# A change to a kernel

A Trainium2 kernel in raw Bass. Each change is traced through the code before it is run; then its result is given, and at the end why.

## The inputs

From the reference program:

~~~python
D_MODEL = 1024
BATCH = 1
SEQ = 256
DEPTH = 2
CHUNK = 64
N_A_LAYERS = DEPTH // 2
N_B_LAYERS = DEPTH - N_A_LAYERS
M_HEADS = 4
M_QK_DIM = D_MODEL // (2 * M_HEADS)
M_V_DIM = D_MODEL // M_HEADS
M_QK_WIDTH = M_HEADS * M_QK_DIM
M_V_WIDTH = M_HEADS * M_V_DIM
M_IN_WIDTH = 2 * M_QK_WIDTH + 2 * M_V_WIDTH + 2 * M_HEADS
GATE_SOFTCAP = 15.0
MH_NORM_EPS = 1e-6
A_HEADS = 16
A_KV_HEADS = 4
A_HEAD_DIM = D_MODEL // A_HEADS
A_GROUP = A_HEADS // A_KV_HEADS
A_KV_WIDTH = A_KV_HEADS * A_HEAD_DIM
WINDOW = 128
WINDOW_CHUNKS = WINDOW // CHUNK
ROPE_THETA = 10000.0
N_EXPERTS = 16
N_GROUPS = 4
EXPERTS_PER_GROUP = N_EXPERTS // N_GROUPS
TOP_K = 2
D_FF_EXPERT = D_MODEL // 2
DN_ALPHA = (2.0 * DEPTH) ** 0.25
DN_BETA = (8.0 * DEPTH) ** -0.25
LN_EPS = 1e-5
kernel_name = 'yoco_mlstm_swa_sink_grouped_moe_deepnorm'
~~~

The reference program's inputs, by name, type and shape:

~~~text
x: float32 [1, 256, 1024]
w_in_a: float32 [1, 1024, 3080]
b_gates_a: float32 [1, 8]
mh_norm_a: float32 [1, 1024]
w_out_a: float32 [1, 1024, 1024]
w_kv_shared: float32 [1024, 512]
w_q_b: float32 [1, 1024, 1024]
sinks_b: float32 [1, 16]
w_out_b: float32 [1, 1024, 1024]
w_router: float32 [1024, 16]
b_router: float32 [16]
w_gu: float32 [2, 16, 1024, 1024]
w_down: float32 [2, 16, 512, 1024]
ln_g: float32 [2, 2, 1024]
ln_b: float32 [2, 2, 1024]
~~~

## The kernel

This version passes the check below. Parts that the changes do not touch are left out, as marked.

~~~python
import concourse.bass as bass
from concourse import mybir
from contextlib import ExitStack
F32 = mybir.dt.float32
I32 = mybir.dt.int32
BF16 = mybir.dt.bfloat16
ACT = mybir.ActivationFunctionType
ALU = mybir.AluOpType
AX_X = mybir.AxisListType.X
SEQ, D = 256, 1024
P = 128
NT = SEQ // P
KC = D // P
HALF = 512
M_HEADS, M_V = 4, 256
M_QK = 128
QK_W, V_W = M_HEADS * M_QK, M_HEADS * M_V
A_HEADS, A_KV, DH, CHUNK = 16, 4, 64, 64
PAIRS = A_HEADS // 2
KV_W = A_KV * DH
EXPERTS, GROUPS, FF = 16, 4, 512
PER_GROUP = EXPERTS // GROUPS
FC = FF // P
SLOTS = 64
USED = 64
GW = 32 + M_HEADS
START = 2
U = 4
TURNS = EXPERTS // U
ALPHA = 4.0 ** 0.25
CAP = 15.0
LN_EPS, MH_EPS = 1e-5, 1e-6
LOW = -1.0e30
NG, ND = 4, 2
G_MIX = [0, 20]
G_EXP = [4, 22]
D_EXP = [0, 17]
D_KV = 16
def build(nc, x, w_in_a, b_gates_a, mh_norm_a, w_out_a, w_kv_shared, w_q_b, sinks_b, w_out_b,
          w_router, b_router, w_gu, w_down, ln_g, ln_b, rope, out):
    ctx = ExitStack()
    with ctx:
        def sb(name, shape, dt=F32):
            return ctx.enter_context(nc.sbuf_tensor(name, shape, dt))
        def sem(name):
            return ctx.enter_context(nc.semaphore(name))
        big = [sb(f"big{n}", [P, KC, D]) for n in range(NG)]
        small = [sb(f"small{n}", [P, FC, D]) for n in range(ND)]
        ident = sb("ident", [P, P])
# ... lines 50 to 52 left out
        rank16 = sb("rank16", [P, EXPERTS])
        rank4 = rank16[:, EXPERTS - GROUPS:EXPERTS]
        rows3 = sb("rows3", [64 + 9, D], BF16)
        row_pick = sb("row_pick", [64 + 9, 9], BF16)
        alpha_i = sb("alpha_i", [P, P])
        h = sb("h", [P, NT, D])
        hT = sb("hT", [P, KC, SEQ])
        bufA = sb("bufA", [P, 2048])
        bufB = sb("bufB", [P, 2048])
        bufC = sb("bufC", [P, 1536])
        v_shift = sb("v_shift", [P, NT, KV_W])
        w_rt = sb("w_rt", [P, KC, EXPERTS])
        b_rt = sb("b_rt", [P, EXPERTS])
# ... lines 66 to 68 left out
        st = sb("st", [P, 160])
# ... lines 70 to 90 left out
        act_g = [bufC[:, 768 + n * 256:768 + (n + 1) * 256] for n in range(2)]
        back = v_shift[:, 0, :]
        heT = bufC[:, 1280:1536]
        spill_w = hT[:, 0:4, :].rearrange("p k n -> p (k n)")
        r_logit = st[:, 0:32]
        r_prob = st[:, 32:64].rearrange("p (t e) -> p t e", t=NT)
        r_sel = st[:, 64:96].rearrange("p (t e) -> p t e", t=NT)
        r_a = st[:, 96:128].rearrange("p (t e) -> p t e", t=NT)
        r_s = st[:, 128:160]
        lgT = bufC[0:EXPERTS, 0:SEQ]
        ro = bufC[:, 1280:1376].rearrange("p (a n) -> p a n", a=3)
        oh1 = ro[:, 0, :].rearrange("p (t e) -> p t e", t=NT)
        oh2 = ro[:, 1, :].rearrange("p (t e) -> p t e", t=NT)
        oh = ro[:, 2, :].rearrange("p (t e) -> p t e", t=NT)
        pos = sb("pos", [P, EXPERTS, NT])
        gate = sb("gate", [P, EXPERTS, NT])
        extra_f = sb("extra_f", [P, 4])
        extra = sb("extra", [P, 1], I32)
        ln = st[:, 0:40].rearrange("p (t n) -> p t n", t=NT)
        pb = [ctx.enter_context(nc.psum_tensor(f"pb{n}", [P, HALF], F32)) for n in range(8)]
        big_in = [[sem(f"big_in{n}_{q}") for q in range(4)] for n in range(NG)]
        small_in = [[sem(f"small_in{n}_{q}") for q in range(2)] for n in range(ND)]
        x_in = [sem(f"x_in{t}") for t in range(NT)]
        gates_w_in, params_in = sem("gates_w_in"), sem("params_in")
# ... lines 115 to 118 left out
        hT_dve, hT_act = sem("hT_dve"), sem("hT_act")
# ... lines 120 to 123 left out
        small_T, small_sb = sem("small_T"), sem("small_sb")
        m_bcast, s_done = sem("m_bcast"), sem("s_done")
        w_arg, w_exp, w_masked, p_ready = sem("w_arg"), sem("w_exp"), sem("w_masked"), sem("p_ready")
        o_done, o_sb, mh_bcast = sem("o_done"), sem("o_sb"), sem("mh_bcast")
        den_done, den_inv = sem("den_done"), sem("den_inv")
        num_done, sq_done, hn_ready = sem("num_done"), sem("sq_done"), sem("hn_ready")
        a2d, d2a = sem("a2d"), sem("d2a")
        mix_done = sem("mix_done")
        ln_rows, ln_std_in, ln_std, ln_ready = sem("ln_rows"), sem("ln_std_in"), sem("ln_std"), sem("ln_ready")
        lgT_done, lgT_sb = sem("lgT_done"), sem("lgT_sb")
        logits, rt_exp_in, rt_exp, chosen, placed, lists = (
            sem("logits"), sem("rt_exp_in"), sem("rt_exp"), sem("chosen"), sem("placed"), sem("lists"))
        pick_ready, pickg_ready = sem("pick_ready"), sem("pickg_ready")
        x_got, x_sb = sem("x_got"), sem("x_sb")
        first_gu = sem("first_gu")
        gu_done, silu_done, he_ready = sem("gu_done"), sem("silu_done"), sem("he_ready")
        heT_done, heT_sb, back_sb = sem("heT_done"), sem("heT_sb"), sem("back_sb")
        mh_used, num_sb, std_ready, rms_in, rms_std, gated = (
            sem("mh_used"), sem("num_sb"), sem("std_ready"), sem("rms_in"), sem("rms_std"), sem("gated"))
# ... lines 143 to 154 left out
        dch, ach = sem("dch"), sem("ach")
        stored = sem("stored")
        block = ctx.enter_context(nc.Block())
        def big_at(n):
            return big[n % NG], big_in[n % NG], n // NG + 1
        def small_at(n):
            return small[n % ND], small_in[n % ND], n // ND + 1
        SCB = [[[0, 1], [4, 5]], [[2, 3], [6, 7]]]
        SC_ORDER = [(t, par, jj) for t in range(NT) for jj in range(2) for par in range(2)]
        @block.sync
        def _(sp):
            def load_big(n, src):
                buf, sems, _ = big_at(n)
                v = src.rearrange("(k p) n -> p k n", p=P)
                for q in range(4):
                    sp.dma_start(buf[:, 2 * q:2 * q + 2, :], v[:, 2 * q:2 * q + 2, :]).then_inc(sems[q], 16)
            def load_small(n, src):
                buf, sems, _ = small_at(n)
                v = src.rearrange("(k p) n -> p k n", p=P)
                for q in range(2):
                    sp.dma_start(buf[:, 2 * q:2 * q + 2, :], v[:, 2 * q:2 * q + 2, :]).then_inc(sems[q], 16)
# ... lines 176 to 185 left out
            for l in range(2):
                G0, D0 = G_EXP[l], D_EXP[l]
                DONE = START + EXPERTS * l
                def load_gu(e, ring=None):
                    load_big(G0 + (e if ring is None else ring), w_gu[l, bass.ds(e, 1)].rearrange("a k n -> (a k) n"))
                def load_dn(e, ring=None):
                    load_small(D0 + (e if ring is None else ring), w_down[l, bass.ds(e, 1)].rearrange("a k n -> (a k) n"))
                if l == 0:
# ... lines 194 to 223 left out
                def next_gu(e, i=0):
                    sp.wait_ge(gu_done, i * U + (DONE + e - 3))
                    load_gu(i * U + e, e)
                def next_dn(e, i=0):
                    sp.wait_ge(y_done, i * U + (DONE + e - 1))
                    load_dn(i * U + e, e)
# ... lines 230 to 262 left out
            for t in range(NT):
                for c in range(2):
                    sp.wait_ge(ln_ready, 2 * (3 * NT + t) + c + 1)
                    sp.dma_start(out[0, t * P:(t + 1) * P, c * HALF:(c + 1) * HALF],
                                 h[:, t, c * HALF:(c + 1) * HALF]).then_inc(stored, 16)
            sp.wait_ge(stored, 16 * 2 * NT)
        NCONST = 6 + (USED < SLOTS)
        @block.gpsimd
        def _(pool):
            nc.gpsimd.memset(ones[:, :], 1.0).then_inc(consts, 1)
            nc.gpsimd.memset(ident[:, :], 0.0).then_inc(consts, 1)
            pool.wait_ge(consts, 2)
            nc.gpsimd.affine_select(out=ident[:, :], in_=ident[:, :], compare_op=ALU.not_equal, fill=1.0, base=0,
# ... lines 276 to 278 left out
            nc.gpsimd.iota(slot_no[:, :], pattern=[[1, SLOTS]], base=0, channel_multiplier=0,
                           allow_small_or_imprecise_dtypes=True).then_inc(consts, 1)
            nc.gpsimd.iota(rank16[:, :], pattern=[[-1, EXPERTS]], base=EXPERTS, channel_multiplier=0,
                           allow_small_or_imprecise_dtypes=True).then_inc(consts, 1)
# ... lines 283 to 295 left out
            for n in range(3):
# ... lines 297 to 299 left out
                if n < 2:
                    nc.gpsimd.tensor_tensor(rows[n + 1], rows[n], part, ALU.subtract).then_inc(rows_part, 1)
                    pool.wait_ge(rows_part, 8 + 2 * n)
            pool.sem_inc(rows_ready, 1)
# ... lines 304 to 315 left out
        def _(pe):
            mm = nc.tensor.matmul
            def wait_big(n, q, i=0):
                _, sems, fill = big_at(n)
                pe.wait_ge(sems[q], i * 16 + 16 * fill)
            def turn(src, n, t, j, bank0):
                for kk in range(4):
                    k = 4 * j + kk
                    last = nc.tensor.transpose(pb[bank0 + 2 * t + j][:, kk * P:(kk + 1) * P],
                                               src[:, t, k * P:(k + 1) * P], ident[:, :])
                last.then_inc(turned, 1)
            def stay_awake(bank, n):
                for _ in range(n):
                    mm(pb[bank][:, :], ident[:, :], ident[:, 0:1].to_broadcast([P, HALF]), start=True, stop=True)
            def turn_h(n, ln_no, t, bank0):
                for j in range(2):
                    pe.wait_ge(ln_ready, 2 * (NT * ln_no + t) + j + 1)
                    turn(h, n, t, j, bank0)
            def wait_hT(n, t):
                pe.wait_ge(hT_act, 3 * n + t + 2)
                if t:
                    pe.wait_ge(hT_dve, n + 1)
            def project(n, t, c, bank, done, between={}):
                w = big_at(n)[0]
                for k in range(KC):
                    if k in between:
                        between[k]()
                    if t == 0 and c == 0 and k % 2 == 0:
                        wait_big(n, k // 2)
                    last = mm(pb[bank][:, :], hT[:, k, t * P:(t + 1) * P], w[:, k, c * HALF:(c + 1) * HALF],
                              start=k == 0, stop=k == KC - 1)
                last.then_inc(done, 1)
            def bcast_row(bank, row, c):
                return mm(pb[bank][:, :], row_pick[:, row:row + 1].to_broadcast([64 + 9, P]),
                          rows3[:, c * HALF:(c + 1) * HALF], start=True, stop=True)
            def ln_bcast(l, which, g0, b0):
                r = 2 * l + which
                for c in range(2):
                    bcast_row(g0 + c, r, c)
                    last = bcast_row(b0 + c, 4 + r, c)
                last.then_inc(ln_rows, 1)
# ... lines 357 to 435 left out
            ln_bcast(0, 0, 4, 6)
            wait_hT(1, 1)
            project(3, 1, 0, 2, mix_done)
            turn_h(2, 0, 0, 0)
            project(3, 1, 1, 3, mix_done)
            PAIRS_E = EXPERTS // 2
            def moe(l):
                for t in range(NT):
                    if t:
                        stay_awake(1, 3)
                        turn_h(2 + 2 * l, 2 * l, t, 0)
                    wait_hT(2 + 2 * l, t)
                    for k in range(KC):
                        last = mm(pb[2 * t][0:EXPERTS, 0:P], w_rt[:, k, :], hT[:, k, t * P:(t + 1) * P],
                                  start=k == 0, stop=k == KC - 1)
                    last.then_inc(lgT_done, 1)
                    if t:
                        for tt in range(NT):
                            pe.wait_ge(lgT_sb, NT * l + tt + 1)
                            last = nc.tensor.transpose(pb[1][:, tt * EXPERTS:(tt + 1) * EXPERTS],
                                                       lgT[:, tt * P:(tt + 1) * P], ident[0:EXPERTS, 0:EXPERTS])
                last.then_inc(logits, 1)
                for _ in range(2):
                    for t in range(NT):
                        for c in range(2):
                            mm(pb[4 + 2 * t + c][:, :], alpha_i[:, :], h[:, t, c * HALF:(c + 1) * HALF],
                               start=True, stop=False, skip_group_check=True)
                pe.wait_ge(chosen, l + 1)
                mm(pb[1][:, 0:16], tri[:, :], oh[:, 0, :], start=True, stop=True)
                mm(pb[1][:, 16:32], ones[:, 0:1].to_broadcast([P, P]), oh[:, 0, :], start=True, stop=False)
                mm(pb[1][:, 16:32], tri[:, :], oh[:, 1, :], start=False, stop=True)
                mm(pb[1][:, 32:48], ones[:, 0:1].to_broadcast([P, P]), oh[:, 0, :], start=True, stop=False)
                mm(pb[1][:, 32:48], ones[:, 0:1].to_broadcast([P, P]), oh[:, 1, :], start=False, stop=True).then_inc(placed, 1)
                def gather(m, P0, ks, bank=1):
                    for k in ks:
                        if k == 0:
                            pe.wait_ge(pick_ready, P0 + (m + 1))
                        if k % 4 == 0 and bank == 1:
                            pe.wait_ge(x_sb, (P0 + m) * 2 + (k // 4 - START))
                        for t in range(NT):
                            last = mm(pb[bank][:, (k % 4) * P:(k % 4 + 1) * P], h[:, t, k * P:(k + 1) * P],
                                      pick[m % 2][:, t, :, :].rearrange("p e s -> p (e s)"),
                                      start=t == 0, stop=t == NT - 1)
                        if k % 4 == 3:
                            last.then_inc(x_got, 1)
                def gate_up(u, i, E0, P0, parts=False):
                    n = G_EXP[l] + u
                    w = big_at(n)[0]
# ... lines 484 to 528 left out
                def scatter(m, E0, P0, last_one):
                    pe.wait_ge(y_sb, (E0 + 2 * m) * 2 + (4 - START))
                    pe.wait_ge(back_sb, P0 + (m + 1))
                    for t in range(NT):
                        for c in range(2):
                            ins = mm(pb[4 + 2 * t + c][:, :], back[:, t * P:(t + 1) * P],
                                     ye[:, c * HALF:(c + 1) * HALF], start=False, stop=last_one,
                                     skip_group_check=True)
                            if last_one:
                                ins.then_inc(mix_done, 1)
# ... lines 539 to 655 left out
            def turn_q(t):
                for jj in range(2):
                    pe.wait_ge(q_rotd, 2 * t + jj + 1)
                    if t:
                        pe.wait_ge(qT_sb, 4)
                    for n in range(4):
                        j = 4 * jj + n
                        last = nc.tensor.transpose(pb[6 + jj][:, n * P:(n + 1) * P], q_rot[t][:, j * P:(j + 1) * P],
                                                   ident[:, :])
                    last.then_inc(qT_done, 1)
# ... lines 666 to 681 left out
            def turn_probs(n0):
                for n in (n0, n0 + 1):
                    t, par, jj = SC_ORDER[n]
                    pe.wait_ge(pn_ready, n + 1)
                    for s in range(4):
                        last = nc.tensor.transpose(pb[SCB[t][par][jj]][:, s * P:(s + 1) * P],
                                                   prob[n % 2][:, s * P:(s + 1) * P], ident[:, :])
                    last.then_inc(pT_done, 1)
# ... lines 690 to 702 left out
            def first_scores():
                turn_q(0)
                pe.wait_ge(kT_sb, 2)
                score(0)
            def second_scores():
                turn_q(1)
                score(1)
# ... lines 710 to 727 left out
        def _(act):
            A = nc.scalar.activation
            n_ach = [0]
            def link(ins):
                n_ach[0] += 1
                ins.then_inc(ach, 1)
                act.wait_ge(ach, n_ach[0])
# ... lines 735 to 742 left out
            def take_hT(n, t, bank0):
                for j in range(t, 2):
                    act.wait_ge(turned, 4 * n + 2 * t + j + 1)
                    A(hT[:, 4 * j:4 * j + 4, t * P:(t + 1) * P],
                      pb[bank0 + 2 * t + j][:, :].rearrange("p (k n) -> p k n", k=4), ACT.Copy).then_inc(hT_act, 1)
            def ln_std_part(n, t):
                act.wait_ge(ln_std_in, NT * n + t + 1)
                A(ln[:, t, 15:16], ln[:, t, 14:15], ACT.Sqrt).then_inc(ln_std, 1)
# ... lines 751 to 754 left out
            act.dma_start(rows[0][8:9], mh_norm_a).then_inc(rows_in, 16)
            act.dma_start(w_rt[:, :, :], w_router.rearrange("(k p) n -> p k n", p=P)).then_inc(params_in, 16)
            act.dma_start(b_rt[:, :], b_router.rearrange("(a n) -> a n", a=1).to_broadcast([P, EXPERTS])).then_inc(params_in, 16)
            for r in range(2):
                act.dma_start(sink[64 * r:64 * r + 64, :].rearrange("p (g a) -> p g a", a=2),
# ... lines 760 to 768 left out
            act.wait_ge(d2a, 1)
            A(tanh_rows, pb[4][0:GW, 0:SEQ], ACT.Tanh, bias=b_gate[:, 0:1], scale=1.0 / CAP).then_inc(gates_read, 1)
            act.wait_ge(gates_read, 1)
            link(A(lane[2], tanh_rows[32:GW, :], ACT.Exp, scale=-CAP))
            A(lane[2], lane[2], ACT.Ln, bias=ones[0:M_HEADS, 0:1]).then_inc(a2d, 1)
            act.wait_ge(rows_ready, 1)
            for n, bank in enumerate((5, 6, 7, 4)):
                act.wait_ge(v_done, n + 1)
                A(val[:, n // 2, (n % 2) * HALF:(n % 2 + 1) * HALF], pb[bank][:, :], ACT.Copy).then_inc(v_sb, 1)
            act.wait_ge(d2a, 2)
            A(st[:, 8:16], st[:, 8:16], ACT.Exp).then_inc(a2d, 1)
            for hd in range(M_HEADS):
                act.wait_ge(w_arg, 2 * hd + 2)
                A(wts[:, hd, :], wts[:, hd, :], ACT.Exp).then_inc(w_exp, 1)
            def o_gate(n, bank):
                act.wait_ge(o_done, n + 1)
                A(gate_o[:, n // 2, (n % 2) * HALF:(n % 2 + 1) * HALF], pb[bank][:, :], ACT.Sigmoid).then_inc(o_sb, 1)
            act.wait_ge(s_done, M_HEADS)
            o_gate(0, 7)
            o_gate(1, 4)
            act.wait_ge(den_inv, 1)
            for hd in range(M_HEADS):
                act.wait_ge(num_done, hd + 1)
                for t in range(NT):
                    c = t * M_HEADS + hd
                    A(wts[:, hd, t * P:t * P + M_V], pb[hd][:, t * M_V:(t + 1) * M_V], ACT.Square,
                      scale=st[:, 16 + c:17 + c], accum_out=st[:, 24 + c:25 + c]).then_inc(sq_done, 1)
                    act.wait_ge(sq_done, hd * 2 + t + 1)
            act.wait_ge(rms_in, 1)
# ... lines 798 to 807 left out
            take_hT(1, 1, 0)
            ln_std_part(0, 0)
            take_hT(2, 0, 0)
            ln_std_part(0, 1)
            def moe(l):
                A(extra_f[:, 3:4], ones[:, 0:1], ACT.Exp)
                for t in range(NT):
                    if t:
                        take_hT(2 + 2 * l, t, 0)
                    act.wait_ge(lgT_done, NT * l + t + 1)
                    A(lgT[:, t * P:(t + 1) * P], pb[2 * t][0:EXPERTS, 0:P], ACT.Copy).then_inc(lgT_sb, 1)
                act.wait_ge(rt_exp_in, l + 1)
                A(r_logit, r_logit, ACT.Exp).then_inc(rt_exp, 1)
                def take_x(m, P0, half, bank=1):
                    act.wait_ge(x_got, (P0 + m) * 2 + (half + 1 - START))
                    A(xe[m % 2][:, 4 * half:4 * half + 4, :].rearrange("p k s -> p (k s)"), pb[bank][:, :], ACT.Copy
                      ).then_inc(x_sb, 1)
                def take_y(u, E0):
                    p = (u % 2) * 64
                    act.wait_ge(y_done, E0 + (u + 1))
                    A(ye[p:p + 64, HALF:2 * HALF], pb[2][64:128, :], ACT.Copy).then_inc(y_sb, 1)
                def silu(u, E0):
                    act.wait_ge(gu_done, E0 + (u + 1))
                    A(act_g[u % 2], pb[0][:, 0:256], ACT.Silu).then_inc(silu_done, 1)
                def one_turn(i, final):
                    E0 = EXPERTS * l + i * U + START
                    P0 = EXPERTS // 2 * l + i * 2 + START
                    for m in range(2):
                        over = final and m == 1
                        silu(2 * m + 1, E0)
                        take_y(2 * m, E0)
                        if not over:
                            take_x(m + 1, P0, 1)
                            silu(2 * m + 2, E0)
                            if not final:
                                take_x(m + 2, P0, 0)
                        take_y(2 * m + 1, E0)
                P1, E1 = EXPERTS // 2 * l + START, EXPERTS * l + START
                for half in range(2):
                    take_x(0, P1, half, bank=1 + 2 * half)
                silu(0, E1)
                take_x(1, P1, 0)
                with act.Fori(0, TURNS - 1) as i:
                    one_turn(i, False)
                one_turn(TURNS - 1, True)
                for t in range(NT):
                    for c in range(2):
                        act.wait_ge(mix_done, 4 * (2 * l + 1) + 2 * t + c + 1)
                        A(res[:, t, c * HALF:(c + 1) * HALF], pb[4 + 2 * t + c][:, :], ACT.Copy).then_inc(res_in, 1)
                s = ov[l]
                rounds = act.value_load(extra[0:1, 0:1], min_val=0, max_val=3)
                with act.If(rounds > 0):
                    with act.Fori(0, rounds) as j:
                        with act.Fori(0, EXPERTS) as e:
                            n = j * EXPERTS + e
                            for half in range(2):
                                act.wait_ge(s["x"], n * 2 + (half + 1))
                                A(xe[0][:, 4 * half:4 * half + 4, :].rearrange("p k s -> p (k s)"), pb[1][:, :], ACT.Copy
                                  ).then_inc(s["xs"], 1)
                            act.wait_ge(s["w_used"], n * (KC + FC) + (KC + START))
                            A(act_g[0], pb[0][:, 0:256], ACT.Silu).then_inc(s["silu"], 1)
                for t in range(NT):
                    ln_std_part(2 * l + 1, t)
# ... lines 871 to 874 left out
            for t in range(NT):
                act.wait_ge(kv_done, t + 1)
                A(v_tok[:, t, :], pb[4 + t][:, KV_W:2 * KV_W], ACT.Copy)
                if t == 0:
                    A(v_shift[0:64, 1, :], pb[4][64:128, KV_W:2 * KV_W], ACT.Copy)
                A(v_shift[64:128, t, :], pb[4 + t][0:64, KV_W:2 * KV_W], ACT.Copy).then_inc(v_split, 1)
            for b in range(2):
                act.wait_ge(kT_done, b + 1)
                A(kT[:, 2 * b:2 * b + 2, :].rearrange("p g n -> p (g n)"), pb[4 + b][:, :], ACT.Copy).then_inc(kT_sb, 1)
            def take_qT(t):
                for jj in range(2):
                    act.wait_ge(qT_done, 2 * t + jj + 1)
                    for ci in range(2):
                        A(qT[:, 2 * jj:2 * jj + 2, 2 * t + ci, :, :],
                          pb[6 + jj][:, :].rearrange("p (g r c q) -> p g r c q", g=2, r=2, c=2)[:, :, :, ci, :],
                          ACT.Copy).then_inc(qT_sb, 1)
            def exps(n):
                t, par, jj = SC_ORDER[n]
                b = SCB[t][par][jj]
                act.wait_ge(mx_ready, n + 1)
                if n >= 2:
                    act.wait_ge(pT_done, n - 1)
                o = 20 * (n % 4)
                for s in range(4):
                    A(prob[n % 2][:, s * P:(s + 1) * P], pb[b][:, s * P:(s + 1) * P], ACT.Exp,
                      bias=st[:, o + 4 + s:o + 5 + s], scale=float(DH) ** -0.5, accum_out=st[:, o + 12 + s:o + 13 + s]
                      ).then_inc(e_done, 1)
                A(st[:, o + 8:o + 12], st[:, o + 8:o + 12], ACT.Exp).then_inc(e_done, 1)
            take_qT(0)
            for n in range(4):
# ... lines 905 to 913 left out
        def _(dve):
            V = nc.vector
            n_dch = [0]
            def link(ins):
                n_dch[0] += 1
                ins.then_inc(dch, 1)
                dve.wait_ge(dch, n_dch[0])
            def take_hT(n, t, bank0):
                if t == 0:
                    return
                dve.wait_ge(turned, 4 * n + 2 * t + 1)
                V.tensor_copy(hT[:, 0:4, t * P:(t + 1) * P], pb[bank0 + 2 * t][:, :].rearrange("p (k n) -> p k n", k=4)
                              ).then_inc(hT_dve, 1)
            def ln_sum(n, t, src, bank0):
                for c in range(2):
                    dve.wait_ge(mix_done, 4 * n + 2 * t + c + 1)
                    cc = slice(c * HALF, (c + 1) * HALF)
                    link(V.scalar_tensor_tensor(out=src[:, t, cc], in0=h[:, t, cc], scalar=ALPHA,
                                                in1=pb[bank0 + 2 * t + c][:, :], op0=ALU.mult, op1=ALU.add))
                    link(V.bn_stats(ln[:, t, 6 * c:6 * c + 6], src[:, t, cc]))
            def ln_tile(n, t, src, g_banks, b_banks):
                link(V.bn_aggr(ln[:, t, 12:14], ln[:, t, 0:12]))
                V.tensor_scalar(ln[:, t, 14:15], ln[:, t, 13:14], LN_EPS, None, ALU.add).then_inc(ln_std_in, 1)
                dve.wait_ge(ln_rows, n + 1)
                for c in range(2):
                    cc = slice(c * HALF, (c + 1) * HALF)
                    V.scalar_tensor_tensor(out=src[:, t, cc], in0=src[:, t, cc], scalar=ln[:, t, 12:13],
                                           in1=pb[g_banks[c]][:, :], op0=ALU.subtract, op1=ALU.mult)
                dve.wait_ge(ln_std, NT * n + t + 1)
                link(V.reciprocal(ln[:, t, 16:17], ln[:, t, 15:16]))
                for c in range(2):
                    cc = slice(c * HALF, (c + 1) * HALF)
                    V.scalar_tensor_tensor(out=h[:, t, cc], in0=src[:, t, cc], scalar=ln[:, t, 16:17],
                                           in1=pb[b_banks[c]][:, :], op0=ALU.mult, op1=ALU.add).then_inc(ln_ready, 1)
            for first in (pick_ready, pickg_ready, he_ready, heT_sb, back_sb, y_sb, ov[0]["zs"], ov[1]["zs"]):
                dve.sem_inc(first, START)
            for t in range(NT):
                take_hT(0, t, 4)
            dve.wait_ge(gates_w_in, 64)
            V.tensor_scalar(b_gate[:, :], b_gate[:, :], 1.0 / CAP, None, ALU.mult).then_inc(d2a, 1)
            dve.wait_ge(a2d, 1)
            link(V.tensor_tensor_scan(out=lane[1], data0=ones[0:M_HEADS, 0:1].to_broadcast([M_HEADS, SEQ]),
                                      data1=lane[2], initial=0.0, op0=ALU.mult, op1=ALU.add))
            link(V.scalar_tensor_tensor(out=lane[3], in0=lane[0], scalar=CAP, in1=lane[1], op0=ALU.mult, op1=ALU.add))
            link(V.tensor_tensor_scan(out=lane[2], data0=lane[3], data1=lane[3], initial=0.0, op0=ALU.max, op1=ALU.max))
            V.tensor_scalar(lane[4], lane[2], -1.0, None, ALU.mult)
            V.tensor_tensor(lane[5], lane[1], lane[2], ALU.subtract).then_inc(lanes_ready, 1)
            dve.wait_ge(small_T, 1)
            link(V.tensor_copy(st[:, 0:8], pb[4][:, 0:8]))
            V.tensor_scalar(st[:, 8:16], pb[4][:, 8:16], 88.0, None, ALU.min).then_inc(d2a, 1)
            dve.wait_ge(d2a, 2)
            dve.sem_inc(small_sb, 1)
            dve.wait_ge(m_bcast, M_HEADS)
            for hd in range(M_HEADS):
                mb = pb[5 + hd // 2][:, (hd % 2) * SEQ:(hd % 2 + 1) * SEQ]
                V.tensor_scalar(wts[:, hd, 0:SEQ], mb, st[:, hd:hd + 1], 0.0, ALU.add, ALU.min).then_inc(w_arg, 1)
                V.tensor_scalar(wts[:, hd, SEQ:SEQ + P], mb[:, P:SEQ], st[:, 4 + hd:5 + hd], 0.0, ALU.add, ALU.min
                                ).then_inc(w_arg, 1)
            for hd in range(M_HEADS):
                dve.wait_ge(s_done, hd + 1)
                dve.wait_ge(w_masked, 2 * hd + 2)
                V.tensor_tensor(wts[:, hd, :], wts[:, hd, :], pb[hd][:, 0:SEQ + P], ALU.mult).then_inc(p_ready, 1)
            dve.wait_ge(den_done, 1)
            dve.wait_ge(a2d, 2)
# ... lines 978 to 982 left out
            dve.wait_ge(sq_done, 8)
            V.tensor_scalar(st[:, 32:40], st[:, 24:32], 1.0 / M_V, MH_EPS, ALU.mult, ALU.add).then_inc(rms_in, 1)
            dve.wait_ge(rms_std, 1)
            link(V.reciprocal(st[:, 40:48], st[:, 32:40]))
# ... lines 987 to 995 left out
                ins.then_inc(gated, 1)
                take_hT(1, t, 0)
            for t in range(NT):
                ln_sum(0, t, h, 0)
                ln_tile(0, t, h, (4, 5), (6, 7))
                take_hT(2, t, 0)
            def route(l):
                def b3(ap, n):
                    return ap.rearrange("p (t o) -> p t o", o=1).to_broadcast([P, NT, n])
                lg = r_logit.rearrange("p (t e) -> p t e", t=NT)
                dve.wait_ge(logits, l + 1)
                dve.wait_ge(params_in, 16 * 6)
                link(V.reduce_max(r_s[:, 0:2], pb[1][:, 0:32].rearrange("p (t e) -> p t e", t=NT), AX_X))
                V.tensor_tensor(lg, pb[1][:, 0:32].rearrange("p (t e) -> p t e", t=NT), b3(r_s[:, 0:2], 16),
                                ALU.subtract).then_inc(rt_exp_in, 1)
                dve.wait_ge(rt_exp, l + 1)
                link(V.reduce_sum(r_s[:, 2:4], lg, AX_X))
                link(V.reciprocal(r_s[:, 4:6], r_s[:, 2:4]))
                link(V.tensor_tensor(r_prob, lg, b3(r_s[:, 4:6], 16), ALU.mult))
                link(V.tensor_tensor(r_sel, r_prob, b_rt[:, :].rearrange("p (o e) -> p o e", o=1).to_broadcast([P, NT, 16]), ALU.add))
                s4 = st[:, 64:96].rearrange("p (q a b) -> p q a b", a=2, b=2)
                hi = r_logit[:, 0:16].rearrange("p (q a) -> p q a", a=2)
                lo = r_logit[:, 16:32].rearrange("p (q a) -> p q a", a=2)
                V.tensor_tensor(hi, s4[:, :, :, 0], s4[:, :, :, 1], ALU.max)
                link(V.tensor_tensor(lo, s4[:, :, :, 0], s4[:, :, :, 1], ALU.min))
                V.tensor_tensor(r_s[:, 0:8], hi[:, :, 0], hi[:, :, 1], ALU.max)
                V.tensor_tensor(r_s[:, 8:16], hi[:, :, 0], hi[:, :, 1], ALU.min)
                link(V.tensor_tensor(r_s[:, 16:24], lo[:, :, 0], lo[:, :, 1], ALU.max))
                link(V.tensor_tensor(r_s[:, 8:16], r_s[:, 8:16], r_s[:, 16:24], ALU.max))
                link(V.tensor_tensor(r_s[:, 0:8], r_s[:, 0:8], r_s[:, 8:16], ALU.add))
                gs = r_s[:, 0:8].rearrange("p (t g) -> p t g", t=NT)
                def first_best(vals, n, rank, key, m, res_):
                    link(V.reduce_max(m, vals, AX_X))
                    link(V.tensor_tensor(key, vals, b3(m, n), ALU.is_equal))
                    link(V.tensor_tensor(key, key, rank[:, :].rearrange("p (o e) -> p o e", o=1).to_broadcast([P, NT, n]), ALU.mult))
                    link(V.reduce_max(m, key, AX_X))
                    link(V.tensor_tensor(res_, key, b3(m, n), ALU.is_equal))
                gm = r_s[:, 8:16].rearrange("p (t g) -> p t g", t=NT)
                first_best(gs, 4, rank4, r_s[:, 16:24].rearrange("p (t g) -> p t g", t=NT), r_s[:, 24:26], gm)
                link(V.tensor_scalar(r_s[:, 16:24], r_s[:, 8:16], 1.0, -LOW, ALU.subtract, ALU.mult))
                q4 = lambda ap: ap.rearrange("p (q a) -> p q a", a=4)
                b4 = lambda ap: ap.rearrange("p (q o) -> p q o", o=1).to_broadcast([P, 8, 4])
                link(V.tensor_tensor(q4(r_logit), q4(st[:, 64:96]), b4(r_s[:, 8:16]), ALU.mult))
                link(V.tensor_tensor(q4(r_logit), q4(r_logit), b4(r_s[:, 16:24]), ALU.add))
                first_best(lg, 16, rank16, r_a, r_s[:, 24:26], oh1)
                link(V.scalar_tensor_tensor(out=r_logit, in0=ro[:, 0, :], scalar=3.0 * LOW, in1=r_logit, op0=ALU.mult, op1=ALU.add))
                first_best(lg, 16, rank16, r_a, r_s[:, 24:26], oh2)
                V.tensor_tensor(oh, oh1, oh2, ALU.add).then_inc(chosen, 1)
                dve.wait_ge(chosen, l + 1)
                link(V.tensor_tensor(r_a, oh, r_prob, ALU.mult))
                link(V.reduce_sum(r_s[:, 0:2], r_a, AX_X))
                link(V.reciprocal(r_s[:, 2:4], r_s[:, 0:2]))
                link(V.tensor_tensor(gate[:, :, :].rearrange("p e t -> p t e"), r_a, b3(r_s[:, 2:4], 16), ALU.mult))
                dve.wait_ge(placed, l + 1)
                pt = pos[:, :, :].rearrange("p e t -> p t e")
                link(V.tensor_tensor(r_a, pb[1][:, 0:32].rearrange("p (t e) -> p t e", t=NT), oh, ALU.mult))
                V.reduce_max(extra_f[:, 0:1], pb[1][:, 32:48], AX_X)
                link(V.tensor_scalar(pt, r_a, 1.0, None, ALU.subtract))
            def count_rounds(l):
                link(V.tensor_scalar(extra_f[:, 1:2], extra_f[:, 0:1], float(USED), None, ALU.is_gt))
                for r in range(2, SEQ // USED if USED == 64 else 4):
                    link(V.tensor_scalar(extra_f[:, 2:3], extra_f[:, 0:1], float(r * USED), None, ALU.is_gt))
                    link(V.tensor_tensor(extra_f[:, 1:2], extra_f[:, 1:2], extra_f[:, 2:3], ALU.add))
                V.tensor_copy(extra[:, :], extra_f[:, 1:2]).then_inc(lists, 1)
            def make_pick(dst, e):
                pt = pos[:, bass.ds(e, 2), :].rearrange("p e t -> p t e").rearrange("p t (e o) -> p t e o", o=1)
                return V.tensor_tensor(dst, slot_no[:, :].rearrange("p (t e s) -> p t e s", t=1, e=1).to_broadcast([P, NT, 2, SLOTS]),
                                       pt.to_broadcast([P, NT, 2, SLOTS]), ALU.is_equal)
            def make_pickg(src, e):
                gt = gate[:, bass.ds(e, 2), :].rearrange("p e t -> p t e").rearrange("p t (e o) -> p t e o", o=1)
                return V.tensor_tensor(pickg, src, gt.to_broadcast([P, NT, 2, SLOTS]), ALU.mult)
            def experts(l):
# ... lines 1068 to 1085 left out
                def times_up(u, E0):
                    dve.wait_ge(silu_done, E0 + (u + 1))
                    V.tensor_tensor(act_g[u % 2], act_g[u % 2], pb[0][:, 256:512], ALU.mult).then_inc(he_ready, 1)
                def take_T(u, E0):
                    dve.wait_ge(heT_done, E0 + (u + 1))
                    V.tensor_copy(heT, pb[3][:, 0:2 * P]).then_inc(heT_sb, 1)
                    if u % 2:
                        V.tensor_copy(back, pb[3][:, 2 * P:4 * P]).then_inc(back_sb, 1)
                def take_y(u, E0):
                    p = (u % 2) * 64
                    dve.wait_ge(y_done, E0 + (u + 1))
                    V.tensor_copy(ye[p:p + 64, 0:HALF], pb[2][0:64, :]).then_inc(y_sb, 1)
                for m in range(2):
                    make_pick(pick[m], 2 * m).then_inc(pick_ready, 1)
# ... lines 1100 to 1107 left out
            def make_pick1(e):
                return V.tensor_tensor(pick[0], slot_no[:, :].rearrange("p (t e s) -> p t e s", t=1, e=1).to_broadcast([P, NT, 2, SLOTS]),
                                       pos[:, bass.ds(e, 1), :].rearrange("p e t -> p t e").rearrange("p t (e o) -> p t e o", o=1)
                                       .to_broadcast([P, NT, 2, SLOTS]), ALU.is_equal)
            def make_pickg1(e):
                return V.tensor_tensor(pickg, pick[0], gate[:, bass.ds(e, 1), :].rearrange("p e t -> p t e")
                                       .rearrange("p t (e o) -> p t e o", o=1).to_broadcast([P, NT, 2, SLOTS]), ALU.mult)
            def overflow(l, rounds):
                s = ov[l]
                with dve.If(rounds > 0):
                    with dve.Fori(0, rounds) as j:
                        V.tensor_scalar(pos[:, :, :], pos[:, :, :], float(USED), None, ALU.subtract).then_inc(s["dve"], 1)
                        with dve.Fori(0, EXPERTS) as e:
                            n = j * EXPERTS + e
# ... lines 1122 to 1131 left out
                            V.tensor_copy(ye[0:64, 0:HALF], pb[2][0:64, :])
                            V.tensor_copy(ye[0:64, HALF:2 * HALF], pb[2][64:128, :]).then_inc(s["ys"], 1)
                            dve.wait_ge(s["z"], n + 1)
                            dve.wait_ge(s["zs"], n * 4 + START)
# ... lines 1136 to 1147 left out
            def moe(l):
                route(l)
                rounds = experts(l)
                for t in range(NT):
                    for c in range(2):
                        dve.wait_ge(res_in, 4 * l + 2 * t + c + 1)
                        link(V.bn_stats(ln[:, t, 6 * c:6 * c + 6], res[:, t, c * HALF:(c + 1) * HALF]))
                overflow(l, rounds)
                for t in range(NT):
                    ln_tile(2 * l + 1, t, res, (1, 0), (3, 2))
# ... lines 1158 to 1160 left out
            def rotate(dst1, dst2, src, t, nh):
                c = cs[:, t, 0:32].rearrange("p (o n) -> p o n", o=1).to_broadcast([P, nh, 32])
                s = cs[:, t, 32:64].rearrange("p (o n) -> p o n", o=1).to_broadcast([P, nh, 32])
                x1, x2 = src[:, :, 0:32], src[:, :, 32:64]
                V.tensor_tensor(dst1, x1, c, ALU.mult)
                link(V.tensor_tensor(dst2, x2, c, ALU.mult))
                V.tensor_tensor(x1, x1, s, ALU.mult)
                link(V.tensor_tensor(x2, x2, s, ALU.mult))
                V.tensor_tensor(dst1, dst1, x2, ALU.subtract)
                return V.tensor_tensor(dst2, dst2, x1, ALU.add)
# ... lines 1171 to 1176 left out
            def rotate_q(t, c):
                dve.wait_ge(q_done, 2 * t + c + 1)
                qd = q_rot[t][:, c * HALF:(c + 1) * HALF].rearrange("p (h n) -> p h n", n=DH)
                rotate(qd[:, :, 0:32], qd[:, :, 32:64], pb[2 + c][:, :].rearrange("p (h n) -> p h n", n=DH), t, 8
                       ).then_inc(q_rotd, 1)
# ... lines 1182 to 1196 left out
            def soft_out(n):
                o = 20 * (n % 4)
                dve.wait_ge(e_done, 5 * (n + 1))
                link(V.tensor_tensor(st[:, o:o + 4], st[:, o + 8:o + 12], st[:, o + 12:o + 16], ALU.add))
                V.reciprocal(st[:, o + 16:o + 20], st[:, o:o + 4]).then_inc(inv_ready, 1)
            def soft_T(n):
                t, par, jj = SC_ORDER[n]
                dve.wait_ge(pT_done, n + 1)
                V.tensor_copy(probT[n % 2], pb[SCB[t][par][jj]][:, :]).then_inc(pT_sb, 1)
            def take_out(n):
                t, _, jj = SC_ORDER[n]
                dve.wait_ge(pv_done, (n + 1) // 2)
                V.tensor_copy(hT[:, 4 * jj:4 * jj + 4, t * P:(t + 1) * P],
                              pb[SCB[t][0][jj]][:, :].rearrange("p (j n) -> p j n", j=4)).then_inc(outT_sb, 1)
# ... lines 1211 to 1230 left out
_INS = ['x', 'w_in_a', 'b_gates_a', 'mh_norm_a', 'w_out_a', 'w_kv_shared', 'w_q_b', 'sinks_b', 'w_out_b',
        'w_router', 'b_router', 'w_gu', 'w_down', 'ln_g', 'ln_b']
def kernel(**inputs):
# ... lines 1234 to 1239 left out
    for name in _INS:
        a = _np.ascontiguousarray(inputs[name])
        arrays[f"in_{name}"] = a
        args.append(nc.dram_tensor(f"in_{name}", a.shape, _mybir.dt.from_np(a.dtype), kind="ExternalInput").ap())
# ... lines 1244 to 1247 left out
    args.append(nc.dram_tensor("rope", table.shape, F32, kind="ExternalInput").ap())
    args.append(nc.dram_tensor("out_0", (1, SEQ, D), F32, kind="ExternalOutput").ap())
# ... lines 1250 to 1253 left out
~~~

## The check

Each version is built for the chip and then run in the instruction-level simulator with its race detector on. The run must end, and the outputs must be finite and agree with the reference within bounds. A version can fail by a data race, a semaphore race, a deadlock, NaN or inf, wrong values, a read of memory that it has not written, or a refusal by the build. The simulator fills memory that was never written with NaN and refuses most reads of bytes that still belong to an earlier tile.

## Change 1, to the kernel above

~~~diff
--- before.py
+++ after.py
@@ -29,8 +29,10 @@
 TURNS = EXPERTS // U
 ALPHA = 4.0 ** 0.25
 CAP = 15.0
+TOP = 2
 LN_EPS, MH_EPS = 1e-5, 1e-6
 LOW = -1.0e30
+TAKEN = 2.0e30
 NG, ND = 4, 2
 G_MIX = [0, 20]
 G_EXP = [4, 22]
@@ -97,11 +99,12 @@
         r_sel = st[:, 64:96].rearrange("p (t e) -> p t e", t=NT)
         r_a = st[:, 96:128].rearrange("p (t e) -> p t e", t=NT)
         r_s = st[:, 128:160]
-        lgT = bufC[0:EXPERTS, 0:SEQ]
         ro = bufC[:, 1280:1376].rearrange("p (a n) -> p a n", a=3)
-        oh1 = ro[:, 0, :].rearrange("p (t e) -> p t e", t=NT)
-        oh2 = ro[:, 1, :].rearrange("p (t e) -> p t e", t=NT)
+        r_low = ro[:, 0, :].rearrange("p (t e) -> p t e", t=NT)
+        r_cut = ro[:, 1, :].rearrange("p (t e) -> p t e", t=NT)
         oh = ro[:, 2, :].rearrange("p (t e) -> p t e", t=NT)
+        top8 = sb("top8", [P, NT, 8])
+        seek = sb("seek", [P, NT, 8])
         pos = sb("pos", [P, EXPERTS, NT])
         gate = sb("gate", [P, EXPERTS, NT])
         extra_f = sb("extra_f", [P, 4])
@@ -130,7 +133,6 @@
         a2d, d2a = sem("a2d"), sem("d2a")
         mix_done = sem("mix_done")
         ln_rows, ln_std_in, ln_std, ln_ready = sem("ln_rows"), sem("ln_std_in"), sem("ln_std"), sem("ln_ready")
-        lgT_done, lgT_sb = sem("lgT_done"), sem("lgT_sb")
         logits, rt_exp_in, rt_exp, chosen, placed, lists = (
             sem("logits"), sem("rt_exp_in"), sem("rt_exp"), sem("chosen"), sem("placed"), sem("lists"))
         pick_ready, pickg_ready = sem("pick_ready"), sem("pickg_ready")
@@ -442,24 +444,18 @@
             def moe(l):
                 for t in range(NT):
                     if t:
-                        stay_awake(1, 3)
+                        stay_awake(3, 3)
                         turn_h(2 + 2 * l, 2 * l, t, 0)
                     wait_hT(2 + 2 * l, t)
                     for k in range(KC):
-                        last = mm(pb[2 * t][0:EXPERTS, 0:P], w_rt[:, k, :], hT[:, k, t * P:(t + 1) * P],
+                        last = mm(pb[2][:, t * EXPERTS:(t + 1) * EXPERTS], hT[:, k, t * P:(t + 1) * P], w_rt[:, k, :],
                                   start=k == 0, stop=k == KC - 1)
-                    last.then_inc(lgT_done, 1)
-                    if t:
-                        for tt in range(NT):
-                            pe.wait_ge(lgT_sb, NT * l + tt + 1)
-                            last = nc.tensor.transpose(pb[1][:, tt * EXPERTS:(tt + 1) * EXPERTS],
-                                                       lgT[:, tt * P:(tt + 1) * P], ident[0:EXPERTS, 0:EXPERTS])
                 last.then_inc(logits, 1)
-                for _ in range(2):
-                    for t in range(NT):
-                        for c in range(2):
-                            mm(pb[4 + 2 * t + c][:, :], alpha_i[:, :], h[:, t, c * HALF:(c + 1) * HALF],
-                               start=True, stop=False, skip_group_check=True)
+                for t in range(NT):
+                    for c in range(2):
+                        mm(pb[4 + 2 * t + c][:, :], alpha_i[:, :], h[:, t, c * HALF:(c + 1) * HALF],
+                           start=True, stop=False, skip_group_check=True)
+                stay_awake(3, 1)
                 pe.wait_ge(chosen, l + 1)
                 mm(pb[1][:, 0:16], tri[:, :], oh[:, 0, :], start=True, stop=True)
                 mm(pb[1][:, 16:32], ones[:, 0:1].to_broadcast([P, P]), oh[:, 0, :], start=True, stop=False)
@@ -814,10 +810,10 @@
                 for t in range(NT):
                     if t:
                         take_hT(2 + 2 * l, t, 0)
-                    act.wait_ge(lgT_done, NT * l + t + 1)
-                    A(lgT[:, t * P:(t + 1) * P], pb[2 * t][0:EXPERTS, 0:P], ACT.Copy).then_inc(lgT_sb, 1)
                 act.wait_ge(rt_exp_in, l + 1)
-                A(r_logit, r_logit, ACT.Exp).then_inc(rt_exp, 1)
+                for t in range(NT):
+                    A(r_prob[:, t, :], pb[2][:, t * EXPERTS:(t + 1) * EXPERTS], ACT.Exp, bias=r_s[:, t:t + 1],
+                      accum_out=r_s[:, 2 + t:3 + t]).then_inc(rt_exp, 1)
                 def take_x(m, P0, half, bank=1):
                     act.wait_ge(x_got, (P0 + m) * 2 + (half + 1 - START))
                     A(xe[m % 2][:, 4 * half:4 * half + 4, :].rearrange("p k s -> p (k s)"), pb[bank][:, :], ACT.Copy
@@ -947,6 +943,7 @@
                                            in1=pb[b_banks[c]][:, :], op0=ALU.mult, op1=ALU.add).then_inc(ln_ready, 1)
             for first in (pick_ready, pickg_ready, he_ready, heT_sb, back_sb, y_sb, ov[0]["zs"], ov[1]["zs"]):
                 dve.sem_inc(first, START)
+            V.memset(seek[:, :, :], LOW)
             for t in range(NT):
                 take_hT(0, t, 4)
             dve.wait_ge(gates_w_in, 64)
@@ -1002,45 +999,50 @@
             def route(l):
                 def b3(ap, n):
                     return ap.rearrange("p (t o) -> p t o", o=1).to_broadcast([P, NT, n])
-                lg = r_logit.rearrange("p (t e) -> p t e", t=NT)
                 dve.wait_ge(logits, l + 1)
                 dve.wait_ge(params_in, 16 * 6)
-                link(V.reduce_max(r_s[:, 0:2], pb[1][:, 0:32].rearrange("p (t e) -> p t e", t=NT), AX_X))
-                V.tensor_tensor(lg, pb[1][:, 0:32].rearrange("p (t e) -> p t e", t=NT), b3(r_s[:, 0:2], 16),
-                                ALU.subtract).then_inc(rt_exp_in, 1)
-                dve.wait_ge(rt_exp, l + 1)
-                link(V.reduce_sum(r_s[:, 2:4], lg, AX_X))
+                V.tensor_reduce(r_s[:, 0:2], pb[2][:, 0:32].rearrange("p (t e) -> p t e", t=NT), AX_X, ALU.max,
+                                negate=True).then_inc(rt_exp_in, 1)
+                dve.wait_ge(rt_exp, NT * (l + 1))
                 link(V.reciprocal(r_s[:, 4:6], r_s[:, 2:4]))
-                link(V.tensor_tensor(r_prob, lg, b3(r_s[:, 4:6], 16), ALU.mult))
-                link(V.tensor_tensor(r_sel, r_prob, b_rt[:, :].rearrange("p (o e) -> p o e", o=1).to_broadcast([P, NT, 16]), ALU.add))
+                for t in range(NT):
+                    last = V.scalar_tensor_tensor(out=r_sel[:, t, :], in0=r_prob[:, t, :], scalar=r_s[:, 4 + t:5 + t],
+                                                  in1=b_rt[:, :], op0=ALU.mult, op1=ALU.add)
+                link(last)
                 s4 = st[:, 64:96].rearrange("p (q a b) -> p q a b", a=2, b=2)
                 hi = r_logit[:, 0:16].rearrange("p (q a) -> p q a", a=2)
-                lo = r_logit[:, 16:32].rearrange("p (q a) -> p q a", a=2)
-                V.tensor_tensor(hi, s4[:, :, :, 0], s4[:, :, :, 1], ALU.max)
-                link(V.tensor_tensor(lo, s4[:, :, :, 0], s4[:, :, :, 1], ALU.min))
-                V.tensor_tensor(r_s[:, 0:8], hi[:, :, 0], hi[:, :, 1], ALU.max)
-                V.tensor_tensor(r_s[:, 8:16], hi[:, :, 0], hi[:, :, 1], ALU.min)
-                link(V.tensor_tensor(r_s[:, 16:24], lo[:, :, 0], lo[:, :, 1], ALU.max))
-                link(V.tensor_tensor(r_s[:, 8:16], r_s[:, 8:16], r_s[:, 16:24], ALU.max))
-                link(V.tensor_tensor(r_s[:, 0:8], r_s[:, 0:8], r_s[:, 8:16], ALU.add))
-                gs = r_s[:, 0:8].rearrange("p (t g) -> p t g", t=NT)
-                def first_best(vals, n, rank, key, m, res_):
-                    link(V.reduce_max(m, vals, AX_X))
-                    link(V.tensor_tensor(key, vals, b3(m, n), ALU.is_equal))
-                    link(V.tensor_tensor(key, key, rank[:, :].rearrange("p (o e) -> p o e", o=1).to_broadcast([P, NT, n]), ALU.mult))
-                    link(V.reduce_max(m, key, AX_X))
-                    link(V.tensor_tensor(res_, key, b3(m, n), ALU.is_equal))
-                gm = r_s[:, 8:16].rearrange("p (t g) -> p t g", t=NT)
-                first_best(gs, 4, rank4, r_s[:, 16:24].rearrange("p (t g) -> p t g", t=NT), r_s[:, 24:26], gm)
-                link(V.tensor_scalar(r_s[:, 16:24], r_s[:, 8:16], 1.0, -LOW, ALU.subtract, ALU.mult))
+                sums = r_s[:, 8:32].rearrange("p (q a) -> p q a", a=3)
+                V.tensor_tensor(sums[:, :, 0:2], s4[:, :, :, 0], s4[:, :, :, 1], ALU.add)
+                link(V.tensor_tensor(hi, s4[:, :, :, 0], s4[:, :, :, 1], ALU.max))
+                link(V.tensor_tensor(sums[:, :, 2], hi[:, :, 0], hi[:, :, 1], ALU.add))
+                gs = r_logit[:, 16:24].rearrange("p (t g) -> p t g", t=NT)
+                link(V.reduce_max(r_logit[:, 16:24].rearrange("p (q o) -> p q o", o=1), sums, AX_X))
+                key = r_logit[:, 24:32].rearrange("p (t g) -> p t g", t=NT)
+                link(V.reduce_max(r_s[:, 0:2], gs, AX_X))
+                for t in range(NT):
+                    last = V.scalar_tensor_tensor(out=key[:, t, :], in0=gs[:, t, :], scalar=r_s[:, t:t + 1], in1=rank4,
+                                                  op0=ALU.is_equal, op1=ALU.mult)
+                link(last)
+                link(V.reduce_max(r_s[:, 2:4], key, AX_X))
+                pen, inside = r_s[:, 8:16], r_s[:, 16:24]
+                for t in range(NT):
+                    V.tensor_scalar(inside[:, 4 * t:4 * t + 4], key[:, t, :], r_s[:, 2 + t:3 + t], None, ALU.is_equal)
+                    last = V.tensor_scalar(pen[:, 4 * t:4 * t + 4], key[:, t, :], r_s[:, 2 + t:3 + t], 1.0,
+                                           ALU.is_equal, ALU.subtract)
+                link(last)
                 q4 = lambda ap: ap.rearrange("p (q a) -> p q a", a=4)
                 b4 = lambda ap: ap.rearrange("p (q o) -> p q o", o=1).to_broadcast([P, 8, 4])
-                link(V.tensor_tensor(q4(r_logit), q4(st[:, 64:96]), b4(r_s[:, 8:16]), ALU.mult))
-                link(V.tensor_tensor(q4(r_logit), q4(r_logit), b4(r_s[:, 16:24]), ALU.add))
-                first_best(lg, 16, rank16, r_a, r_s[:, 24:26], oh1)
-                link(V.scalar_tensor_tensor(out=r_logit, in0=ro[:, 0, :], scalar=3.0 * LOW, in1=r_logit, op0=ALU.mult, op1=ALU.add))
-                first_best(lg, 16, rank16, r_a, r_s[:, 24:26], oh2)
-                V.tensor_tensor(oh, oh1, oh2, ALU.add).then_inc(chosen, 1)
+                link(V.scalar_tensor_tensor(out=q4(ro[:, 0, :]), in0=b4(pen), scalar=-LOW, in1=q4(st[:, 64:96]),
+                                            op0=ALU.mult, op1=ALU.add))
+                for t in range(NT):
+                    last = V.max(top8[:, t, :], r_low[:, t, :])
+                link(last)
+                link(V.tensor_copy(seek[:, :, 0:TOP], top8[:, :, 0:TOP]))
+                for t in range(NT):
+                    last = V.match_replace(r_cut[:, t, :], seek[:, t, :], r_low[:, t, :], TAKEN)
+                link(last)
+                V.scalar_tensor_tensor(out=q4(ro[:, 2, :]), in0=q4(ro[:, 1, :]), scalar=TAKEN, in1=b4(inside),
+                                       op0=ALU.is_equal, op1=ALU.mult).then_inc(chosen, 1)
                 dve.wait_ge(chosen, l + 1)
                 link(V.tensor_tensor(r_a, oh, r_prob, ALU.mult))
                 link(V.reduce_sum(r_s[:, 0:2], r_a, AX_X))
~~~

### Trace

1. The diff in order.
 - Constants: `TOP = 2`, `TAKEN = 2.0e30`.
 - Buffers: `lgT`, `oh1` and `oh2` go; `r_low` and `r_cut` take the two `ro` rows; `top8` and `seek` are new, 64 bytes per partition each.
 - Semaphores: `lgT_done` and `lgT_sb` go.
 - PE `moe`: `stay_awake` moves from bank 1 to bank 3; logits go straight to `pb[2]`, columns 0:16 for t=0 and 16:32 for t=1; the transpose block goes; one pass of alpha matmuls goes; `stay_awake(3, 1)` is added.
 - ACT `moe`: the `lgT` copies go; Exp reads `pb[2]` with a bias, writes `r_prob` and accumulates into `r_s[:, 2:4]`, raising `rt_exp` twice per layer.
 - DVE: a memset of `seek`, and `route` rewritten with `max` and `match_replace`.

2. Removed waits. The only users of `lgT_done` and `lgT_sb` in the printed code are the deleted lines in PE and ACT. The deleted ACT wait held nothing else; `act.wait_ge(rt_exp_in, l + 1)` still gates Exp. For `rt_exp`, ACT increments 2 per layer, and DVE waits for `NT * (l + 1)`, 2 then 4. These agree.

3. New DVE work. The negated maximum goes to `r_s[:, 0:2]`, and ACT reads it as bias after `rt_exp_in`. The reciprocal reads `r_s[:, 2:4]` after both Exps. `sums` fills `r_s[:, 8:32]` as 8 rows of 3: cross-pair sums and the sum of the two pair maxima. The maximum of max+max, lo0+lo1 style pairs: columns 0 and 1 are within-pair sums, since `s4[..., 0]` and `s4[..., 1]` are the two elements of a pair, and column 2 is the best of each pair added. The best two of four are covered. `pen` is 0 or -1, times `-LOW` = 1e30, giving 0 or -1e30 added to the scores.

4. Does `match_replace` mark outsiders? The other six `seek` entries are -1e30, and an excluded score rounds to exactly -1e30 in fp32, so outsiders can be replaced by `TAKEN`. The final line multiplies by `b4(inside)`, which zeroes them. Inside the chosen group only the two top values match. That closes the selection. The memset of `seek` precedes `tensor_copy(seek[:, :, 0:TOP], ...)` on the same engine by many linked instructions, so all eight entries are written.

5. Two groups in one bank. Each t's eight matmuls start and stop before the other t's begin, in disjoint columns. The Trainium skill's PSUM page states that `first_mm` clears bits, not data, so the t=1 start alone leaves columns 0:16 in place. This part holds.

6. Who else uses `pb[2]` between the t=0 logits and their read? For t=1, `turn_h(2 + 2 * l, 2 * l, t, 0)` calls `turn`, which writes `pb[bank0 + 2 * t + j]`. With bank0=0, t=1, j=0 that is `pb[2]`, columns 0:512 over kk=0..3. PE order is therefore: logits t=0 into `pb[2][:, 0:16]`, then transposes of h over all of `pb[2]`, then logits t=1 into 16:32. The t=0 logits are overwritten by transposed h before `logits` is raised. Previously the t=0 logits stood in `pb[0]`, and `pb[2]` was used only at t=1, after the transposes were taken. So tile 0 is routed on values of h: wrong experts and gates on every schedule.

7. Is the earlier write of the t=0 logits ordered behind the last reader of `pb[2]`? For l=0 that bank holds the mixer output: `project(3, 1, 0, 2, mix_done)` fills `pb[2]` and `project(3, 1, 1, 3, mix_done)` fills `pb[3]`. DVE reads them in `ln_sum(0, 1, h, 0)`: `in1=pb[bank0 + 2 * t + c]` gives banks 2 and 3.
 PE enters `moe(0)` at t=0 with only `wait_hT(2, 0)`, that is `hT_act` >= 8. ACT raises this in `take_hT(2, 0, 0)`, three counts per earlier n making 6, plus 2. Those copies need `turned`, which needs `ln_ready` 1 and 2, raised by DVE in `ln_tile(0, 0, ...)`. DVE runs `ln_sum(0, 1, ...)` after that `ln_tile`. So the chain covers DVE only up to tile 0; nothing in it comes from the tile 1 read. The new matmul into `pb[2][:, 0:16]` and DVE's read of `pb[2]` are unordered.

8. The same question for `stay_awake(3, 3)`. It stands before `turn_h` and its `ln_ready` wait, straight after the t=0 logits, with no wait of its own. It writes all of `pb[3]`, while `ln_sum(0, 1)` with c=1 reads `pb[3]` after `mix_done` 4, the increment of the project that PE finishes just before `moe`. PE then has only eight 16-column matmuls before `pb[3]` is overwritten, while DVE begins its 512-column read of the same bank. An overlap is likely in time as well as unordered. The PSUM page says a TensorE write and a VectorE access to one bank and quadrant at once is a collision. Before the change the filler wrote `pb[1]`, whose ACT reader is covered by `hT_act` >= 8.

9. The remaining placements. `stay_awake(3, 1)` after the alpha matmuls follows `wait_hT(2 + 2 * l, 1)`, whose `hT_act` count covers ACT's copy of `pb[3]`, and `hT_dve` covers `pb[2]`. The `tri` matmuls into `pb[1]` follow `chosen`. Exp reads `pb[2]` after `rt_exp_in`, which follows `logits`. `V.tensor_reduce` takes a single PSUM input, and `match_replace` has SBUF operands only. For l=1 the preceding normalisation is partly left out, and is not needed.

10. Weighing. Two faults stand. The unordered PE writes against DVE's tile 1 residual read, in banks 2 and 3 of layer 0, come first in time and break the ordering whatever the values. The overwritten t=0 logits would give finite wrong outputs, certain but visible only at the comparison. With the race detector on, the forecast is a data race, met at the t=0 logits or the filler writes to `pb[3]`; wrong values is the next possibility.

Verdict before the run: it fails with a data race (chance of passing: 2 in 100).

### Result

The version failed with a data race.

~~~text
PsumBankConflict: PSUM bank conflict (core 0): PE WRITE(pb2) and the earlier DVE READ(pb2) both use PSUM bank 2, partitions 0-31, and nothing orders them: the earlier instruction is DVE instruction #50 and engine PE is only synchronized with DVE instructions through #49.
Prior Instruction I-3927 : DVE TensorScalarPtr wait:S[mix_done]>=3 out=[dt.float32@h_set+1024:[[2048, 128], [1, 512]]] in=[dt.float32@h_set+1024:[[2048, 128], [1, 512]], 1.4142135623730951, dt.float32@pb2_set:[[512, 128], [1, 512]]] op0=AluOpType.mult reverse0=False op1=AluOpType.add reverse1=False apply_transpose=False is_tensor_scalar_addr=False is_scalar_tensor_tensor=True is_tensor_tensor_scan=False negate_second_output=False  update:S[dch]++1
Current Instruction I-1181 :  PE Matmult wait:S[hT_act]>=8 out=[dt.float32@pb2_set:[[512, 128], [1, 16]]] in=[dt.float32@w_rt_set:[[128, 128], [1, 16]], dt.float32@hT_set:[[2048, 128], [1, 128]]] start_tensor_calc=True stop_tensor_calc=False tile_size=(128, 128) tile_position=(0, 0) 
Prior Instruction Traceback:
  File
~~~

## Trying a fix

Step 7 found this race: I-1181, the 16-column PE write waiting for `hT_act` 8, against I-3927, `ln_sum`'s read after `mix_done` 3. Bank 0 is behind that wait and also avoids step 6's overwrite. Step 8's filler returns to bank 1, likewise drained.

~~~diff
--- before.py
+++ after.py
@@ -445,9 +445,9 @@
                 for t in range(NT):
                     if t:
-                        stay_awake(3, 3)
+                        stay_awake(1, 3)
                         turn_h(2 + 2 * l, 2 * l, t, 0)
                     wait_hT(2 + 2 * l, t)
                     for k in range(KC):
-                        last = mm(pb[2][:, t * EXPERTS:(t + 1) * EXPERTS], hT[:, k, t * P:(t + 1) * P], w_rt[:, k, :],
+                        last = mm(pb[0][:, t * EXPERTS:(t + 1) * EXPERTS], hT[:, k, t * P:(t + 1) * P], w_rt[:, k, :],
                                   start=k == 0, stop=k == KC - 1)
                 last.then_inc(logits, 1)
@@ -813,5 +813,5 @@
                 act.wait_ge(rt_exp_in, l + 1)
                 for t in range(NT):
-                    A(r_prob[:, t, :], pb[2][:, t * EXPERTS:(t + 1) * EXPERTS], ACT.Exp, bias=r_s[:, t:t + 1],
+                    A(r_prob[:, t, :], pb[0][:, t * EXPERTS:(t + 1) * EXPERTS], ACT.Exp, bias=r_s[:, t:t + 1],
                       accum_out=r_s[:, 2 + t:3 + t]).then_inc(rt_exp, 1)
                 def take_x(m, P0, half, bank=1):
@@ -1002,5 +1002,5 @@
                 dve.wait_ge(logits, l + 1)
                 dve.wait_ge(params_in, 16 * 6)
-                V.tensor_reduce(r_s[:, 0:2], pb[2][:, 0:32].rearrange("p (t e) -> p t e", t=NT), AX_X, ALU.max,
+                V.tensor_reduce(r_s[:, 0:2], pb[0][:, 0:32].rearrange("p (t e) -> p t e", t=NT), AX_X, ALU.max,
                                 negate=True).then_inc(rt_exp_in, 1)
                 dve.wait_ge(rt_exp, NT * (l + 1))
~~~

Both tiles' logits now stay in `pb[0]`, whose tile 0 readers are finished, while the tile 1 transposes use `pb[2]` and `pb[3]`. No semaphore count or space total changes. Both readers of the logits finish before `chosen`, which precedes later expert work. The remaining risk is in the first run of the rewritten routing: `match_replace`, the negated reduction, the accumulated Exp, and layer 1, partly left out. That weighs little beside the traced ordering. Chance of passing: 87 in 100.

The patched version passed the check.

The pass confirms that bank 0 for the logits and bank 1 for the filler leave no reported conflict, and that the rewritten routing agrees with the reference; the patched version was not run on a chip. It cures the fault and adds no wait. Of the change it takes back the move of the filler before `turn_h` from bank 1 to bank 3, and the t=0 logits stand in `pb[0]` again; the logits still skip the transpose block, and the rewritten routing stays. The filler hunk is not proven alone, since no run tested step 8's race. Swapping the two banks, logits in `pb[1]` and filler in `pb[0]`, looks equally ordered from the code.

## Why change 1 failed

The rule, from the PSUM page of the Trainium skill, is that accesses by TensorE and VectorE to one bank and quadrant need an order, whatever the columns. Before the change, the tile 1 logits entered `pb[2]` only after `turn_h` had waited for `ln_ready` 3 and 4, which DVE raises after its tile 1 read.

A chip is exposed too: the PSUM page says such a collision raises an error and returns wrong data, and an early write replaces 16 unread columns of the mixer output.

The trace in hindsight. The forecast was right. Step 7 decided it and names the reported pair. Step 3 is false where it calls the first two of three columns "cross-pair sums": `s4[:, :, :, 0]` and `s4[:, :, :, 1]` are the members of one pair, so two columns are within-pair and only the third is cross-pair; the same step says so later. Its "lo0+lo1" matches nothing in the new code either: the `lo` lines are deleted, and no sum of pair minima is formed.

Step 6's overwrite is certain from the code, but the run stopped before any comparison could show it. The patched version lacks it, since the tile 1 transposes use banks 2 and 3 while the logits stay in bank 0. Step 8's race on `pb[3]` was likewise not reported by a run, and `stay_awake(1, 3)` removes it. The simulator pass supports the selection in steps 3 and 4 and, for two groups now in `pb[0]`, step 5. Step 9's layer 1 remark rests partly on left-out lines.

To carry over. When logits or filler matmuls move to another PSUM bank, list that bank's last reader on each engine and check that the wait in front of the new write covers that reader's instruction. Also check which later writes, such as the next tile's transposes, reach the bank before the logits are read.
